# Two-block network with attention, retention, gated convolution and product-key routing

A Trainium2 kernel in Tile, and a series of changes to it. Each change is traced through the code, then its result is given.

Large linear layers split each fp32 operand into a high and a low F32R part with `split` and sum three products per layer in PSUM through `mm3`. In `block2`, `unit` runs once for each of 16 heads and two groups of 256 queries: logits go to PSUM, the softmax goes to `pr`, TensorE transposes it, and the product with the values in `vt` goes to `ao_dram`. From within each unit, `fill` issues convolution taps and the jobs `conv_g`, `conv_a` and `gate`, which leave their results in `zs_dram` and `sg_dram`. After `inner.close()` a second phase reads these DRAM buffers back, forms the two gated products `ma` and `m`, and applies `w2_out`. The waits between engines come from the recorded reads and writes of each tile, and a tile of a rotating tag waits for its slot to be released.

## The inputs

The reference program's inputs, by name, type and shape:

~~~text
x: float32 [1, 512, 1024]
meta_tokens: float32 [16, 1024]
attn_norm_g: float32 [1, 1024]
w_in: float32 [1, 1024, 3080]
fox_forget_b: float32 [1, 8]
ret_norm_g: float32 [1, 512]
w_out: float32 [1, 1024, 1024]
ffn_norm_g: float32 [1, 1024]
w_up: float32 [1, 1024, 5632]
conv_w: float32 [1, 3, 2816]
conv_b: float32 [1, 2816]
w_down: float32 [1, 2816, 1024]
final_norm_g: float32 [1024]
c_2: float32 [1, 1024]
ctx_2: float32 [1, 256, 1024]
c_ctx_2: float32 [1024]
w_mod_2: float32 [1, 1024, 6144]
b_mod_2: float32 [1, 6144]
norm1_g_2: float32 [1, 1024]
norm2_g_2: float32 [1, 1024]
w_in_2: float32 [1, 1024, 4512]
q_norm_g_2: float32 [1, 256]
w_uq_2: float32 [1, 256, 1536]
kv_norm_g_2: float32 [1, 128]
w_ukv_2: float32 [1, 128, 2048]
w_o_mla_2: float32 [1, 1024, 1024]
conv_w_2: float32 [1, 31, 1024]
conv_b_2: float32 [1, 1024]
conv_ln_g_2: float32 [1, 1024]
conv_ln_b_2: float32 [1, 1024]
w_pw_2: float32 [1, 1024, 1024]
w_out_2: float32 [1, 1024, 1024]
w_pq_2: float32 [1, 1024, 2048]
sub_keys_2: float32 [1, 8, 2, 128, 128]
u_experts_2: float32 [1, 16384, 1024]
v_experts_2: float32 [1, 16384, 1024]
final_g_2: float32 [1024]
~~~

## The kernel

This version passes the check below. Parts that the changes do not touch are left out, as marked.

~~~python
from contextlib import ExitStack
import numpy as np
import concourse.bass as bass
import concourse.tile as tile
from concourse import mybir
F32 = mybir.dt.float32
F32R = mybir.dt.float32r
BF16 = mybir.dt.bfloat16
F16 = mybir.dt.float16
I32 = mybir.dt.int32
U32 = mybir.dt.uint32
AF = mybir.ActivationFunctionType
ALU = mybir.AluOpType
AX = mybir.AxisListType
P = 128
D = 1024
KT = 8
SEQ = 512
NM = 16
NT = SEQ + NM
H1 = NT // 2
C0 = 12
NF = NT - C0
H2 = NF // 2
NCV = 15
EPS = 1e-6
NFF = 22
def f(ap):
    return ap.bitcast(F32)
class Kern:
    def __init__(self, ctx, tc, a, out):
        self.ctx, self.tc, self.nc, self.a, self.out = ctx, tc, tc.nc, a, out
        self.n = 0
        self.bg = []
        self.ssacc = {}
        self.pre = []
    def t(self, pool, shape, dt, tag, bufs=1):
        self.n += 1
        return pool.tile(shape, dt, tag=tag, name=f"{tag}_{self.n}", bufs=bufs)
    def setup(self):
        nc = self.nc
        ctx, tc = self.ctx, self.tc
        self.cp = ctx.enter_context(tc.tile_pool(name="cp", bufs=1))
        self.wp = ctx.enter_context(tc.tile_pool(name="wp", bufs=1))
        self.gp = ctx.enter_context(tc.tile_pool(name="gp", bufs=1))
        self.ident = self.const("ident", "c_ident")
        self.ones = self.t(self.cp, [P, P], F32, "ones")
        nc.vector.memset(self.ones, 1.0)
        self.zero = self.t(self.cp, [P, 8], F32, "zero")
        nc.vector.memset(self.zero, 0.0)
    def psum(self, stack, name, **tags):
        self.pp = stack.enter_context(self.tc.tile_pool(name=name, bufs=1, space=bass.MemoryType.PSUM))
        self.ptags = tags
    def pt(self, tag):
        banks, bufs = self.ptags[tag]
        return self.t(self.pp, [P, 512] if banks == 1 else [P, banks, 512], F32, "ps" + tag, bufs=bufs)
    def const(self, tag, name):
        src = self.a[name]
        t = self.t(self.cp, list(src.shape), src.dtype, tag)
        self.nc.sync.dma_start(t, src)
        return t
    def sub(self, eng, dst, x, hi):
        if eng == "pool":
            self.nc.gpsimd.tensor_tensor(dst, x, f(hi), op=ALU.subtract)
        else:
            self.nc.vector.tensor_tensor(dst, x, f(hi), op=ALU.subtract)
    def split(self, src, hi, lo, hi_eng="act", lo_eng="dve"):
        nc = self.nc
        if hi_eng == "act":
            nc.scalar.activation(hi, src, AF.Copy)
        else:
            nc.vector.tensor_copy(hi, src)
        self.sub(lo_eng, lo, src, hi)
    def prefetch(self, src, lo_eng="dve"):
        self.pre.append((src.tensor.name, src.offset, self.load_w(src, lo_eng, pre=True)))
    def load_w(self, src, lo_eng="dve", pre=False):
        if self.pre and not pre:
            name, off, w = self.pre.pop(0)
            assert (name, off) == (src.tensor.name, src.offset)
            return w
        n = 1
        for s in src.shape[1:]:
            n *= s
        assert n <= 1024
        raw = self.t(self.wp, [P, 1024], F32, "wraw", bufs=3)
        hi = self.t(self.wp, [P, 1024], F32R, "whi", bufs=2)
        lo = self.t(self.wp, [P, 1024], F32R, "wlo", bufs=2)
        shp = list(src.shape[1:])
        def v(t):
            t = t[:, :n]
            if len(shp) == 2:
                t = t.rearrange("p (a b) -> p a b", b=shp[1])
            return t
        self.nc.sync.dma_start(v(raw), src)
        self.split(raw[:, :n], hi[:, :n], lo[:, :n], lo_eng=lo_eng)
        return v(hi), v(lo)
    def mm3(self, outs, wh, wl, xh, xl, first, last):
        nc = self.nc
        for o, c in outs:
            nc.tensor.matmul(o, wh, xh[:, c], start=first, stop=False)
        for o, c in outs:
            nc.tensor.matmul(o, wh, xl[:, c], start=False, stop=False)
        for o, c in outs:
            nc.tensor.matmul(o, wl, xh[:, c], start=False, stop=last)
    def lin(self, outs, w, xh, xl, ks=None, first=True, last=True):
        wh, wl = w
        ks = ks if ks is not None else [(k, k) for k in range(wh.shape[1])]
        for i, (kw, kx) in enumerate(ks):
            self.mm3(outs, wh[:, kw], wl[:, kw], xh[:, kx], xl[:, kx],
                     first and i == 0, last and i == len(ks) - 1)
    def warm(self, fn):
        t = self.t(self.cp, [P, 1], F32, "warm")
        self.nc.scalar.activation(t, self.ones[:, :1], fn)
    def offs(self, n):
        m = 1 if n <= 512 else 2
        h = n // m
        o = [0] if h <= P else sorted(set(list(range(0, h - P + 1, P)) + [h - P]))
        return [(b, h * b, x, min(h, P)) for b in range(m) for x in o]
    def newton(self, pool, v, dst):
        nc = self.nc
        nc.scalar.activation(dst, v, AF.Sqrt)
        nc.vector.reciprocal(dst, dst)
        u = self.t(pool, [P, 8], F32, "nwu", bufs=2)[:v.shape[0], :v.shape[1]]
        nc.vector.tensor_tensor(u, v, dst, op=ALU.mult)
        nc.vector.scalar_tensor_tensor(u, u, -0.5, dst, op0=ALU.mult, op1=ALU.mult)
        nc.vector.scalar_tensor_tensor(dst, u, 1.5, dst, op0=ALU.add, op1=ALU.mult)
    def bank(self, pt, b):
        return pt[:, b] if len(pt.shape) == 3 else pt
    def ss_mm(self, ss, sq, first, last):
        o = self.offs(sq.shape[-1])
        rows, nb = o[0][3], len(o)
        c = self.bank(ss, 0)[:rows]
        if first:
            self.nc.tensor.matmul(c[:, :nb], self.ones[:, :rows], self.zero[:, :nb], start=True, stop=False)
        for i, (_, h, x, m) in enumerate(o):
            self.nc.tensor.matmul(c[:, i:i + 1], sq[:, h + x:h + x + m], self.ones[:, 0:1], start=False, stop=False)
        if last:
            self.nc.tensor.matmul(c[:, :nb], self.ones[:, :rows], self.zero[:, :nb], start=False, stop=True)
    def rstd_cols(self, ss, n, scale, pool):
        o = self.offs(n)
        v = self.t(pool, [P, 8], F32, "nwv", bufs=2)[:o[0][3], :len(o)]
        y = self.t(pool, [P, 8], F32, "nwy", bufs=2)[:o[0][3], :len(o)]
        self.nc.vector.tensor_scalar(v, self.bank(ss, 0)[:o[0][3], :len(o)], scale, EPS, op0=ALU.mult, op1=ALU.add)
        self.newton(pool, v, y)
        return y
    def row(self, dst, ps, y, n):
        nc = self.nc
        for i, (b, h, x, m) in enumerate(self.offs(n)):
            nc.tensor.matmul(self.bank(ps, b)[:, x:x + m], y[:, i:i + 1].to_broadcast([m, P]), self.ident[:m, :m],
                             start=True, stop=True)
        if n <= 512:
            nc.scalar.activation(dst, self.bank(ps, 0)[:, :n], AF.Copy)
        else:
            nc.scalar.activation(dst.rearrange("p (a b) -> p a b", a=2), ps[:, :, :n // 2], AF.Copy)
    def rstd(self, dst, ss, scale, pool):
        n = dst.shape[1]
        self.row(dst, ss, self.rstd_cols(ss, n, scale, pool), n)
    def ss_add(self, pool, ss, xk, k, n, gain=None, tag="sa", wd=NT):
# ... lines 159 to 174 left out
        if k == n - 1:
            self.ss_mm(ss, sq, False, True)
    def norm_out(self, pool, x, rs, gain, hi, lo, bias=None, nk=KT):
        nc = self.nc
        n = x.shape[2]
# ... lines 180 to 188 left out
    def bg_run(self, n):
        for _ in range(n):
            if self.bg:
                self.bg.pop(0)()
# ... lines 193 to 201 left out
            def job(e, cb=cb, dst=dst):
                raw = self.t(self.wp, [P, 1024], F32, "wraw", bufs=3)
                nc.sync.dma_start(raw, a["w_mod"][e])
                scr = self.t(pool, [P, D], BF16, "scr")
                nc.vector.scalar_tensor_tensor(scr, raw, 1.0, cb, op0=ALU.mult, op1=ALU.mult,
                                               accum_out=dst[:, e:e + 1])
            for e in range(n):
                self.bg.append(lambda e=e, job=job: job(e))
    def block1(self):
# ... lines 211 to 220 left out
        ap = stack.enter_context(tc.tile_pool(name="attn", bufs=1))
# ... lines 222 to 232 left out
        def h2(x):
            return x.rearrange("p (a b) -> p a b", a=2)
        def proj(src):
            w = self.load_w(src)
            pt = self.pt("C")
            self.lin([(pt[:, i, :H1], o2[i]) for i in range(2)], w, hh, hl)
            return pt[:, :, :H1]
# ... lines 240 to 296 left out
        fp = stack.enter_context(tc.tile_pool(name="ffn", bufs=1))
# ... lines 298 to 358 left out
    def ctx_load(self):
        t = self.t(self.gp, [P, KT, NT], F32, "X").rearrange("p a b -> p (a b)")
        h = self.t(self.gp, [P, KT * NT], F32R, "Z")
        def v(x, i):
            return x[:, KT * 256 * i:KT * 256 * (i + 1)].rearrange("p (a b) -> p a b", a=KT)
        cx = v(t, 0)
        self.nc.sync.dma_start(cx, self.a["ctxT"])
        return cx, v(h, 0), v(h, 1)
    def ctx_norm(self, pool, ctx):
        cx, ch, cl = ctx
        ss = self.pt("A")
        for k in range(KT):
            self.ss_add(pool, ss, cx[:, k], k, KT, tag="g")
        rs = self.t(pool, [P, 256], F32, "rc")
        self.rstd(rs, ss, 1.0 / D, pool)
        self.norm_out(pool, cx, rs, self.ac, ch, cl, bias=self.modc[:, 0:8])
    def ctx_proj(self, ctx):
        _, ch, cl = ctx
        self.ckr = self.t(self.cp, [P, 2, 256], F32, "ckr")
        for i, w in enumerate(("w2_ckv", "w2_kr")):
            pt = self.pt("A")
            self.lin([(pt[:, 0, :256], slice(0, 256))], self.load_w(self.a[w]), ch, cl)
            self.nc.scalar.activation(self.ckr[:, i], pt[:, 0, :256], AF.Copy)
    def mod_fin(self):
# ... lines 383 to 395 left out
        nc.vector.scalar_tensor_tensor(self.ac, modc[:, 8:16], 1.0, g1n, op0=ALU.add, op1=ALU.mult)
    def forget(self, ap, hh, hl, o2, h2):
        nc, a = self.nc, self.a
        fb = self.const("fb", "fox_forget_b")
# ... lines 400 to 425 left out
    def fox(self, ap, proj, h2, mh, ml, tt):
        nc, a = self.nc, self.a
        K = self
# ... lines 429 to 437 left out
        class Fox:
            def __init__(s):
                s.qm = K.t(ap, [P, 8, 4], F32, "qm")
                s.km = K.t(ap, [P, 4, NM], F32, "km")
                nc.gpsimd.memset(s.qm, 0.0)
                s.q, s.k = {}, {}
            def qk(s, p):
# ... lines 445 to 462 left out
                s.k[p] = (kh, kl)
            def unit(s, p, hs, tp):
                h = 2 * p + hs
                r = slice(64 * hs, 64 * hs + 64)
                qh, ql = s.q[h]
                kh, kl = s.k[p]
                vh, vl = s.v
                nb = 2 * tp + 2
                pth = K.t(ap, [P, 4, 256], F32R, "u0", bufs=2)
                ptl = K.t(ap, [P, 4, 256], F32R, "u1", bufs=2)
                pmh = K.t(ap, [NM, 256], F32R, "pmh")
                pml = K.t(ap, [NM, 256], F32R, "pml")
                nc.gpsimd.memset(f(pth[:, nb - 1, :P]), 0.0)
                nc.gpsimd.memset(f(ptl[:, nb - 1, :P]), 0.0)
                for i2 in range(2):
                    i = 2 * tp + i2
                    c = NM + P * i
                    ns = c + P
                    sp = K.pt("A")
                    cols = [(0, 0, ns)] if ns <= 512 else [(0, 0, H1), (1, H1, H1)]
                    lg = [(sp[:, b, :w], slice(x, x + w)) for b, x, w in cols]
                    for o, x in lg:
                        nc.tensor.matmul(o, qh[:, c:c + P], kh[:, x], start=True, stop=False)
                    for o, x in lg:
                        nc.tensor.matmul(o, qh[:, c:c + P], kl[:, x], start=False, stop=False)
                    for o, x in lg:
                        nc.tensor.matmul(o, ql[:, c:c + P], kh[:, x], start=False, stop=False)
                    b, _, w = cols[-1]
                    nc.tensor.matmul(sp[:, b, w - P:w], identb, mask_b, start=False, stop=False)
                    for o, x in lg:
                        nc.tensor.matmul(o, selr[:, h:h + 1].to_broadcast([P, P]), K.cc[:, x], start=False, stop=True)
                    view = sp[:, :len(cols), :w]
                    mx = K.t(ap, [P, 1], F32, "mx", bufs=4)
                    nc.vector.tensor_reduce(mx, view, op=ALU.max, axis=AX.XY, negate=True)
                    pr = K.t(ap, [P, NT], F32, "pr", bufs=2)
                    sm = K.t(ap, [P, 1], F32, "smx", bufs=4)
                    nc.scalar.activation(pr[:, :ns].rearrange("p (a b) -> p a b", a=len(cols)), view, AF.Exp,
                                         bias=mx, accum_out=sm)
                    nc.vector.reciprocal(sm, sm)
                    nc.vector.tensor_scalar(pr[:, :ns], pr[:, :ns], sm, None, op0=ALU.mult)
                    tq = K.pt("B")
                    for j in range(i + 1):
                        cj = tt[j + 1][0]
                        nc.tensor.transpose(tq[:, j * P:j * P + P], pr[:, cj:cj + P], K.ident)
                    cs = slice(i2 * P, i2 * P + P)
                    K.split(tq[:, :(i + 1) * P].rearrange("p (a b) -> p a b", b=P), pth[:, :i + 1, cs], ptl[:, :i + 1, cs])
                    tm = K.pt("B")
                    nc.tensor.transpose(tm[:NM, :P], pr[:, :NM], K.ident)
                    K.split(tm[:NM, :P], pmh[:, cs], pml[:, cs])
                op = K.pt("B")[:, :256]
                vs = slice(P * p, P * p + P)
                for n_, (x, y) in enumerate(((vh, pmh), (vh, pml), (vl, pmh))):
                    nc.tensor.matmul(op, x[:NM, 0, vs], y, start=n_ == 0, stop=False)
                for j in range(nb):
                    for n_, (x, y) in enumerate(((vh, pth), (vh, ptl), (vl, pth))):
                        nc.tensor.matmul(op, x[:, j + 1, vs], y[:, j], start=False, stop=j == nb - 1 and n_ == 2)
                c = slice(4 + 256 * tp, 260 + 256 * tp)
                K.split(op[r], mh[r, 4 + p, c], ml[r, 4 + p, c])
            def meta(s):
                K.fox_meta(ap, s.qm, s.km, s.v[0], s.v[1], mh, ml)
# ... lines 523 to 564 left out
    def retention(self, ap, proj, vproj, h2, g_ret, mh, ml, tt):
# ... lines 566 to 587 left out
        sgm = self.t(ap, [P, 4, 4], F32, "sgm")
        def finish(o, n, sg, h):
            sq = self.t(ap, [P, 512], F32, "nt", bufs=2)[:, :n]
            nc.scalar.activation(sq, o, AF.Square)
            ss = self.pt("B")
            self.ss_mm(ss, sq, True, True)
            rs = self.t(ap, [P, 512], F32, "rs")[:, :n]
            self.rstd(rs, ss, 1.0 / P, ap)
            return rs
        def head(h):
# ... lines 598 to 629 left out
            for j in (0, 2, 3, 4, 1):
# ... lines 631 to 636 left out
                for b, q0, n in pieces:
# ... lines 638 to 650 left out
                    self.split(sd[:nj, :n], sh[:nj, :n], sl[:nj, :n], lo_eng="pool")
                    o = op[:, 0, :4] if b == 0 else op[:, 1, q0 - NM:]
                    for n_, (x, y) in enumerate(((rvh, sh), (rvh, sl), (rvl, sh))):
                        nc.tensor.matmul(o, x[:nj, j, vs], y[:nj, :n], start=j == 0 and n_ == 0,
                                         stop=(j == 1 or b == 0) and n_ == 2)
            nc.scalar.activation(om[:, h], op[:, 0, :4], AF.Copy)
            prg = proj(a["w_rg"][h])
            sg = self.t(ap, [P, NT], F32, "pr", bufs=2)
            nc.scalar.activation(h2(sg), prg, AF.Silu)
            nc.gpsimd.tensor_copy(sgm[:, h], sg[:, C0:NM])
            o = op[:, 1]
            rs = finish(o, 512, None, h)
            nc.vector.scalar_tensor_tensor(rs, rs, g_ret[:, h:h + 1], sg[:, NM:], op0=ALU.mult, op1=ALU.mult)
            mx = self.t(ap, [P, 512], F32, "nt", bufs=2)
            nc.vector.tensor_tensor(mx, o, rs, op=ALU.mult)
            self.split(mx, mh[:, h, 4:], ml[:, h, 4:])
        return head
    def block2(self, res, r1, r2):
        nc, a, tc = self.nc, self.a, self.tc
        x = res[:, :, 4:NF]
        qg = self.const("qg", "q_norm_g")
        kg = self.const("kg", "kv_norm_g")
# ... lines 673 to 677 left out
        bi = inner.enter_context(tc.tile_pool(name="bi", bufs=1))
        self.psum(inner, "psb", A=(2, 2), B=(1, 2), C=(1, 1), F=(1, 1))
        cw = self.t(bi, [P, KT, 31], F32, "cw2")
        nc.sync.dma_start(cw, a["conv_w_2"])
        hh = self.t(self.gp, [P, KT, NT], F32R, "X")[:, :, :SEQ]
        hl = self.t(self.gp, [P, KT, NT], F32R, "Z")[:, :, :SEQ]
        KC = SEQ + 256
        kb = [self.t(bi, [P, 4, KC], F32R, f"kb{i}") for i in range(2)]
        pt0 = self.t(bi, [P, 12, 256], F32R, "pt0")
        self.norm_out(bi, x, r2, self.a1, hh, hl, bias=mod[:, 0:8])
        xs = self.xs_dram
        nc.scalar.dma_start(xs, x)
        yt = self.t(self.gp, [P, KT * NT], F32R, "Y")
        zs = self.zs_dram
        pts = [(pt0[:, :6], pt0[:, 6:]), (yt[:, 0:1536].rearrange("p (a b) -> p a b", a=6), yt[:, 1536:3072].rearrange("p (a b) -> p a b", a=6))]
        lat = slice(0, SEQ)
        def proj(src):
            w = self.load_w(src)
            pt = self.pt("A")
            self.lin([(pt[:, 0], lat)], w, hh, hl)
            return pt[:, 0]
        pl = proj(a["w2_ckv"])
        pc = self.ckr[:, 0]
        sq = self.t(bi, [P, KC], F32, "pr", bufs=3)
        nc.scalar.activation(sq[:, lat], pl, AF.Square)
        nc.scalar.activation(sq[:, SEQ:], pc, AF.Square)
        ss = self.pt("A")
        self.ss_mm(ss, sq, True, True)
        rs = self.t(bi, [P, KC], F32, "pr", bufs=3)
        self.rstd(rs, ss, 1.0 / P, bi)
        ckv = self.t(bi, [P, KC], F32, "ckv")
# ... lines 709 to 711 left out
        ckl = self.t(bi, [P, KC], F32R, "ckl")
        self.split(ckv, ckh, ckl)
        c4 = self.t(bi, [P, SEQ], F32, "qh", bufs=2)
        nc.sync.dma_start(c4, a["c_c4"])
        s4 = self.t(bi, [P, SEQ], F32, "ql", bufs=2)
        nc.sync.dma_start(s4, a["c_s4"])
        pt = proj(a["w2_kr"])
        pt2 = proj(a["w2_krs"])
        kr = self.t(bi, [P, KC], F32, "pr", bufs=3)
        t1 = self.t(bi, [P, NT], F32, "nt", bufs=2)[:, :SEQ]
        nc.vector.tensor_tensor(kr[:, :SEQ], pt, c4, op=ALU.mult)
        nc.vector.tensor_tensor(t1, pt2, s4, op=ALU.mult)
        nc.vector.tensor_tensor(kr[:, :SEQ], kr[:, :SEQ], t1, op=ALU.add)
        nc.scalar.activation(kr[:, SEQ:], self.ckr[:, 1], AF.Copy)
        for i in range(2):
            for x_, r in ((0, slice(64, 128)), (1, slice(0, 64))):
                self.split(kr[r], kb[i][r, 2 * x_], kb[i][r, 2 * x_ + 1])
        cq = self.t(bi, [P, 2, SEQ], F32, "cq")
        ss = self.pt("B")
# ... lines 731 to 738 left out
        for e in range(2):
            nc.vector.scalar_tensor_tensor(cq[:, e], cq[:, e], qg[:, e:e + 1], rs, op0=ALU.mult, op1=ALU.mult)
            self.split(cq[:, e], cqh[:, e], cql[:, e])
        cse = [self.t(bi, [P, SEQ], F32, f"cs{x}") for x in range(2)]
        for x_ in range(2):
            nc.sync.dma_start(cse[x_], a["c_cs"][:, x_])
        taps = []
        def conv_g(ct):
            w = self.load_w(a["w2_conv"][8 + ct])
            pg = self.pt("F")
            self.lin([(pg, lat)], w, hh, hl)
            y = self.t(bi, [P, SEQ + 30], F32, "y", bufs=2)
            nc.gpsimd.memset(y[:, :15], 0.0)
            nc.gpsimd.memset(y[:, 15 + SEQ:], 0.0)
            nc.scalar.activation(y[:, 15:15 + SEQ], pg, AF.Sigmoid)
            ys[ct] = y
        def conv_a(ct):
            w = self.load_w(a["w2_conv"][ct])
            pa = self.pt("F")
            self.lin([(pa, lat)], w, hh, hl)
            y = ys[ct]
            nc.vector.tensor_tensor(y[:, 15:15 + SEQ], pa, y[:, 15:15 + SEQ], op=ALU.mult)
            zc = self.t(bi, [P, SEQ], F32, "z", bufs=2)
            zp = self.t(bi, [P, 2, SEQ], F32, "zp")
            def tap(i):
                for j in range(2 * i, min(2 * i + 2, NCV)):
                    if j == 0:
                        nc.vector.tensor_scalar(zc, y[:, :SEQ], cw[:, ct, 0:1], cb[:, ct:ct + 1], op0=ALU.mult, op1=ALU.add)
                    else:
                        nc.vector.scalar_tensor_tensor(zc, y[:, j:j + SEQ], cw[:, ct, j:j + 1], zc, op0=ALU.mult, op1=ALU.add)
                for j in range(NCV + 2 * i, min(NCV + 2 * i + 2, 31)):
                    zj = zp[:, 0] if j == NCV else zp[:, 1]
                    nc.gpsimd.tensor_tensor(zj, y[:, j:j + SEQ], cw[:, ct, j:j + 1].to_broadcast([P, SEQ]), op=ALU.mult)
                    if j > NCV:
                        nc.gpsimd.tensor_tensor(zp[:, 0], zp[:, 0], zj, op=ALU.add)
                if i == 7:
                    nc.gpsimd.tensor_tensor(zc, zc, zp[:, 0], op=ALU.add)
                    nc.gpsimd.dma_start(zs[:, ct], zc)
            for i in range(8):
                taps.append(lambda i=i: tap(i))
        def small_w(src, n, tag):
            raw = self.t(bi, [P, n], F32, tag + "r")
            nc.sync.dma_start(raw.rearrange("p (a b) -> p a b", b=src.shape[-1]) if len(src.shape) == 3 else raw, src)
            hi = self.t(bi, [P, n], F32R, tag + "h")
            lo = self.t(bi, [P, n], F32R, tag + "l")
            self.split(raw, hi, lo)
            return hi, lo
        vt = [self.t(bi, [P, 6, P], F32R, f"v{i}") for i in range(2)]
        qs = {}
        def prep_k(p):
            wkh, wkl = small_w(a["w2_uk"][p], P, "wk")
            pk = self.pt("A")
            o = [(pk[:, i, :384], slice(384 * i, 384 * i + 384)) for i in range(2)]
            self.mm3(o, wkh, wkl, ckh, ckl, True, True)
            for hs in range(2):
                r = slice(64 * hs, 64 * hs + 64)
                v = [kb[p % 2][r, 2 * hs + y].rearrange("p (a b) -> p a b", a=2) for y in range(2)]
                self.split(pk[r, :, :384], v[0], v[1])
        def prep(h):
            p, hs = h // 2, h % 2
            r = slice(64 * hs, 64 * hs + 64)
            wqh, wql = small_w(a["w2_uq"][h], 256, "wq")
            pq = self.pt("C")
            for e in range(2):
                self.mm3([(pq, lat)], wqh[:, e * P:e * P + P], wql[:, e * P:e * P + P],
                         cqh[:, e], cql[:, e], e == 0, e == 1)
            qf = self.t(bi, [P, NT], F32, "nt", bufs=2)[:, :SEQ]
            nc.vector.tensor_tensor(qf, pq, cse[hs], op=ALU.mult)
            qh = self.t(bi, [P, SEQ], F32R, "qh", bufs=2)
            ql = self.t(bi, [P, SEQ], F32R, "ql", bufs=2)
            self.split(qf, qh, ql)
            qs[h] = (qh, ql)
            if hs == 0:
                prep_k(p)
            wv = self.t(bi, [P, 64], F32, "wv", bufs=2)
            nc.sync.dma_start(wv, a["w2_uv"][p][:, r])
            pv = self.pt("C")
            for s_ in range(6):
                nc.tensor.matmul(pv[:, s_ * 64:s_ * 64 + 64], ckv[:, s_ * P:s_ * P + P], wv, start=True, stop=True)
            self.split(pv[:, :384].rearrange("p (a b) -> p a b", a=6), vt[hs][:, :, :64], vt[hs][:, :, 64:])
        def unit(h, qq):
            p, hs = h // 2, h % 2
            r = slice(64 * hs, 64 * hs + 64)
            qh, ql = qs[h]
            v = vt[hs]
            kh, kl = kb[p % 2][:, 2 * hs], kb[p % 2][:, 2 * hs + 1]
            pth, ptl = pts[qq]
            for i2 in range(2):
                c = (2 * qq + i2) * P
                sp = self.pt("A")
                o = [(sp[:, b, :384], slice(384 * b, 384 * b + 384)) for b in range(2)]
                self.mm3(o, qh[:, c:c + P], ql[:, c:c + P], kh, kl, True, True)
                view = sp[:, :, :384]
                mx = self.t(bi, [P, 1], F32, "mx", bufs=4)
                nc.vector.tensor_reduce(mx, view, op=ALU.max, axis=AX.XY, negate=True)
                pr = self.t(bi, [P, KC], F32, "pr", bufs=3)
                sm = self.t(bi, [P, 1], F32, "smx", bufs=4)
                nc.scalar.activation(pr.rearrange("p (a b) -> p a b", a=2), view, AF.Exp, bias=mx, accum_out=sm)
                nc.vector.reciprocal(sm, sm)
                nc.vector.tensor_scalar(pr, pr, sm, None, op0=ALU.mult)
                cs_ = slice(i2 * P, i2 * P + P)
                for b in range(2):
                    tp = self.pt("B")[:, :384]
                    for j in range(3):
                        nc.tensor.transpose(tp[:, j * P:j * P + P], pr[:, (3 * b + j) * P:(3 * b + j + 1) * P],
                                            self.ident)
                    jj = slice(3 * b, 3 * b + 3)
                    self.split(tp.rearrange("p (a b) -> p a b", a=3), pth[:, jj, cs_], ptl[:, jj, cs_])
                fill(1, i2)
            op = self.pt("C")[:, :256]
            for s_ in range(6):
                nc.tensor.matmul(op, v[:, s_], pth[:, s_], start=s_ == 0, stop=s_ == 5)
                if s_ < 5:
                    nc.tensor.matmul(op[:64], v[:, s_, :64], ptl[:, s_], start=False, stop=False)
                if s_ == 0:
                    nc.tensor.matmul(op[:64], v[:, 5, :64], ptl[:, 5], start=False, stop=False)
            cq_ = slice(256 * qq, 256 * qq + 256)
            rc = self.t(bi, [P, 256], F32, "rc", bufs=2)
            nc.scalar.activation(rc[r], op[64:], AF.Copy)
            nc.vector.tensor_tensor(rc[r], op[:64], rc[r], op=ALU.add)
            nc.sync.dma_start(self.ao_dram[r, p, cq_], rc[r])
        def gate(e):
            w = self.load_w(a["w2_gate"][e], lo_eng="pool")
            pg = self.pt("F")
            self.lin([(pg, lat)], w, hh, hl)
            sg = self.t(bi, [P, NT], F32, "nt", bufs=2)[:, :SEQ]
            nc.scalar.activation(sg, pg, AF.Copy)
            nc.scalar.dma_start(self.sg_dram[:, e], sg)
        ys = {}
        jobs = []
        for ct in range(8):
            jobs += [lambda ct=ct: conv_g(ct), lambda ct=ct: conv_a(ct), lambda ct=ct: gate(2 * ct),
                     lambda ct=ct: gate(2 * ct + 1)]
        def fill(nt, nj):
            for q, n in ((taps, nt), (jobs, nj)):
                for _ in range(n):
                    if q:
                        q.pop(0)()
        prep(0)
        fill(0, 2)
        for h in range(16):
            unit(h, 0)
            if h + 1 < 16:
                prep(h + 1)
            unit(h, 1)
        fill(99, 99)
        inner.close()
        self.prefetch(a["w2_omla"][0])
        bc = inner.enter_context(tc.tile_pool(name="bc", bufs=1))
        self.psum(inner, "psc", A=(1, 6), B=(1, 2))
        ma = self.t(bc, [P, KT, SEQ], F32, "ma")
        z = self.t(self.gp, [P, KT, NT], F32, "Y")[:, :, :SEQ]
        nc.gpsimd.dma_start(z, zs)
        ss = self.pt("B")
        for k in range(KT):
            nc.tensor.matmul(ss, self.ones, z[:, k], start=k == 0, stop=k == KT - 1)
        aoh = self.t(self.gp, [P, KT, NT], F32R, "X")[:, :, :SEQ]
        aol = self.t(self.gp, [P, KT, NT], F32R, "Z")[:, :, :SEQ]
        for k in range(KT):
            xe = self.t(bc, [P, SEQ], F32, "xe", bufs=3)
            nc.sync.dma_start(xe, self.ao_dram[:, k])
            self.split(xe, aoh[:, k], aol[:, k])
        mu = self.t(bc, [P, SEQ], F32, "mu")
        nc.scalar.activation(mu, ss, AF.Copy, scale=1.0 / D)
        ss = self.pt("B")
        for k in range(KT):
            nc.vector.tensor_tensor(z[:, k], z[:, k], mu, op=ALU.subtract)
            self.ss_add(bc, ss, z[:, k], k, KT)
        rs = self.t(bc, [P, SEQ], F32, "rs")
        self.rstd(rs, ss, 1.0 / D, bc)
        yh = self.t(bc, [P, KT, SEQ], F32R, "yh")
        yl = self.t(bc, [P, KT, SEQ], F32R, "yl")
        for k in range(KT):
            tmp = self.t(bc, [P, NT], F32, "nt", bufs=2)[:, :SEQ]
            nc.vector.tensor_tensor(tmp, z[:, k], rs, op=ALU.mult)
            nc.scalar.activation(tmp, tmp, AF.Silu, scale=lng[:, k:k + 1], bias=lnb[:, k:k + 1])
            self.split(tmp, yh[:, k], yl[:, k], lo_eng="pool")
        def gated(g, e, w_, parts):
            sg = self.t(bc, [P, SEQ], F32, "sg", bufs=2)
            nc.sync.dma_start(sg, self.sg_dram[:, 8 * g + e])
            nc.scalar.activation(sg, sg, AF.Sigmoid)
            w = self.load_w(a[w_][e])
            py = self.pt("A")
            for i, (xh, xl) in enumerate(parts):
                n = xh.shape[1]
                self.lin([(py, lat)], w, xh, xl, ks=[(n * i + k, k) for k in range(n)], first=i == 0,
                         last=i == len(parts) - 1)
            return py, sg
        for e in range(KT):
            py, sg = gated(0, e, "w2_omla", [(aoh, aol)])
            nc.vector.tensor_tensor(ma[:, e], py, sg, op=ALU.mult)
        mh = self.t(bc, [P, KT, SEQ], F32R, "mh")
        ml = self.t(bc, [P, KT, SEQ], F32R, "ml")
        self.warm(AF.Sqrt)
        for e in range(KT):
            py, sg = gated(1, e, "w2_pw", [(yh, yl)])
            m = self.t(bc, [P, SEQ], F32, "m", bufs=2)
            nc.vector.tensor_tensor(m, py, sg, op=ALU.mult)
            nc.vector.tensor_tensor(m, m, ma[:, e], op=ALU.add)
            self.split(m, mh[:, e], ml[:, e])
        ss = self.pt("B")
        x2 = self.t(self.gp, [P, KT, NT], F32, "Y")[:, :, :SEQ]
        for e in range(KT):
            w = self.load_w(a["w2_out"][e])
            xe = self.t(bc, [P, SEQ], F32, "xe", bufs=3)
            nc.sync.dma_start(xe, xs[:, e])
            nc.vector.scalar_tensor_tensor(xe, xe, self.g_fin[:, e:e + 1], r1, op0=ALU.mult, op1=ALU.mult)
            pt = self.pt("A")
            self.lin([(pt, lat)], w, mh, ml)
            nc.vector.scalar_tensor_tensor(x2[:, e], pt, mod[:, 16 + e:17 + e], xe, op0=ALU.mult, op1=ALU.add)
            self.ss_add(bc, ss, x2[:, e], e, KT)
        self.prefetch(a["w2_pq"][0])
        self.prefetch(a["w2_pq"][1])
        rs = self.t(self.cp, [P, NF], F32, "rsg")[:, :SEQ]
        self.rstd(rs, ss, 1.0 / D, bc)
        inner.close()
        return x2, rs
    def dump(self, h, l, pool):
        nc = self.nc
        for k in range(KT):
            t = self.t(pool, [P, SEQ], F32, "dump", bufs=2)
            nc.vector.tensor_tensor(t, f(h[:, k]), f(l[:, k]), op=ALU.add)
            nc.sync.dma_start(self.out[:, k * SEQ:(k + 1) * SEQ], t)
    def route(self, pa, h2h, h2l, gd, fill):
        nc, a = self.nc, self.a
        lat = slice(0, SEQ)
        TG = 8
        TB = 64
        iob = self.t(pa, [P, 16], F32, "io16")
        nc.gpsimd.dma_start(iob, a["c_iota16"])
        iof = self.t(pa, [P, P], F32, "iof")
        nc.gpsimd.dma_start(iof, a["c_iota"])
        ior = self.t(pa, [P, P, TG], F16, "ior")
        nc.gpsimd.tensor_copy(ior, iof[:, :, None].to_broadcast([P, P, TG]))
        best = self.t(pa, [P, 4, 8, 16], F32, "best")
        ee = [self.t(pa, [P, 4, 8, 16], F32, f"e{x}") for x in range(2)]
        def top16(src, n, v, ix, tag):
            s2 = self.t(pa, [P, n], F32, tag, bufs=2)
            nc.vector.max(v[:, 0:8], src)
            nc.vector.max_index(ix[:, 0:8], v[:, 0:8], src)
            nc.vector.match_replace(s2, v[:, 0:8], src, -3.0e38)
            nc.vector.max(v[:, 8:16], s2)
            nc.vector.max_index(ix[:, 8:16], v[:, 8:16], s2)
        for h in range(8):
            tv, tif = [], []
            for p in range(2):
                w = self.load_w(a["w2_pq"][2 * h + p], lo_eng="pool")
                sk = self.t(pa, [P, P], F32, "sk", bufs=2)
                nc.sync.dma_start(sk, a["sub_keys"][2 * h + p])
                pt = self.pt("Q")
                self.lin([(pt, lat)], w, h2h, h2l)
                qf = self.t(pa, [P, NT], F32, "nt", bufs=2)[:, :SEQ]
                nc.scalar.activation(qf, pt, AF.Copy)
                sc = self.pt("S")
                for i in range(4):
                    nc.tensor.matmul(sc[:, i * P:i * P + P], qf[:, i * P:i * P + P], sk, start=True, stop=True)
                v = self.t(pa, [P, 4, 16], F32, f"tv{p}", bufs=2)
                ix = self.t(pa, [P, 4, 16], U32, f"ti{p}", bufs=2)
# ... lines 997 to 1003 left out
            for i in range(4):
# ... lines 1005 to 1007 left out
                top16(cand.rearrange("p a b -> p (a b)"), 256, best[:, i, h], ci[:, i], "c2")
            fill(2)
            for p in range(2):
                sel = self.t(pa, [P, 4, 16], U32, "sel", bufs=2)
                if p == 0:
                    nc.vector.tensor_scalar(sel, ci, 4, None, op0=ALU.logical_shift_right)
                else:
                    nc.vector.tensor_scalar(sel, ci, 15, None, op0=ALU.bitwise_and)
                sf = self.t(pa, [P, 4, 16], F32, "sf", bufs=2)
                nc.vector.tensor_copy(sf, sel)
                eq = self.t(pa, [P, P * TB], F32, "gs", bufs=2)[:, :1024].rearrange("p (a b c) -> p a b c", a=4, b=16)
                nc.vector.tensor_tensor(eq.rearrange("p a b c -> p (a b) c"),
                                        sf.rearrange("p a b -> p (a b)")[:, :, None].to_broadcast([P, 64, 16]),
                                        iob[:, None, :].to_broadcast([P, 64, 16]), op=ALU.is_equal)
                nc.gpsimd.tensor_tensor(eq, eq, tif[p][:, :, None, :].to_broadcast([P, 4, 16, 16]), op=ALU.mult)
                nc.vector.tensor_reduce(ee[p][:, :, h], eq, op=ALU.add, axis=AX.X)
        g = self.t(pa, [P, 4, 8, 16], F32, "gate")
        gv = g.rearrange("p a b c -> p (a b) c")
        bv = best.rearrange("p a b c -> p (a b) c")
        nc.vector.tensor_tensor(gv, bv, bv[:, :, 0:1].to_broadcast([P, 32, 16]), op=ALU.subtract)
        nc.scalar.activation(g, g, AF.Exp)
        sm = self.t(pa, [P, 32, 1], F32, "gsm")
        nc.vector.tensor_reduce(sm, gv, op=ALU.add, axis=AX.X)
        nc.vector.reciprocal(sm, sm)
        nc.vector.tensor_tensor(gv, gv, sm.to_broadcast([P, 32, 16]), op=ALU.mult)
        tr = []
        for x in (ee[0], ee[1], g):
# ... lines 1035 to 1039 left out
        for x in range(2):
            d = self.t(pa, [P, SEQ], F16, f"e16{x}")
            nc.scalar.activation(d, tr[x], AF.Copy)
            e16.append(d)
        gt = self.t(pa, [P, NT], F32, "nt", bufs=2)[:, :SEQ]
        nc.scalar.activation(gt, tr[2], AF.Copy, scale=1024.0)
        ghi = self.t(pa, [P, SEQ], F16, "ghi")
        nc.vector.tensor_copy(ghi, gt)
        glo = self.t(pa, [P, SEQ], F16, "glo")
        nc.vector.tensor_tensor(glo, gt, ghi, op=ALU.subtract)
        for tb in range(SEQ // TB):
            gs = self.t(pa, [P, P * TB], F32, "gs", bufs=2).rearrange("p (a b) -> p a b", b=TB)
            for tg in range(0, TB, TG):
                c = slice(tb * TB + tg, tb * TB + tg + TG)
                def bc(x):
                    return x[:, None, c].to_broadcast([P, P, TG])
                if tg % 32 == 0:
                    fill(1)
                oa = self.t(pa, [P, P, TG], F16, "oa", bufs=2)
                oh = self.t(pa, [P, P, TG], F16, "oh", bufs=3)
# ... lines 1060 to 1076 left out
    def peer(self, x, rs):
# ... lines 1078 to 1080 left out
        gd = nc.dram_tensor("g_dram", [8, P, P, 64], F32, kind="Internal").ap()
        sd = nc.dram_tensor("s_dram", [P, P, SEQ], F32, kind="Internal").ap()
        NSP = self.nsp
        stack = ExitStack()
        pa = stack.enter_context(tc.tile_pool(name="pa", bufs=1))
# ... lines 1086 to 1093 left out
        def ucol(pool, j):
            w = self.load_w(a["w2_u"][j], lo_eng="pool" if j < NSP else "dve")
            pt = self.pt("U")
            self.lin([(pt, lat)], w, h2h, h2l)
            s = self.t(pool, [P, SEQ], F32, "s", bufs=2)
            nc.scalar.activation(s, pt, AF.Gelu)
            return s
        todo = list(range(NSP))
        def fill(n):
            for _ in range(n):
                if todo:
                    j = todo.pop(0)
                    nc.scalar.dma_start(sd[j], ucol(pa, j))
# ... lines 1107 to 1110 left out
        pb = stack.enter_context(tc.tile_pool(name="pb", bufs=1))
        self.psum(stack, "pse", U=(1, 3), V=(1, 4), N=(1, 1))
        acc = self.t(pb, [P, KT, SEQ], F32, "acc")
        GJ = 4
# ... lines 1115 to 1155 left out
def wtile(w, m=P):
    k, e = w.shape
    return np.ascontiguousarray(w.reshape(k // P, P, e // m, m).transpose(2, 1, 0, 3))
def wcols(w):
    k, e = w.shape
    return np.ascontiguousarray(w.reshape(k // P, P, e).transpose(1, 0, 2))
def cols(v):
    return np.ascontiguousarray(v.reshape(-1, P).T)
def consts():
# ... lines 1165 to 1181 left out
    c["c_rep"] = np.tile(np.eye(NM, dtype=np.float32), (1, 8))
# ... lines 1183 to 1190 left out
    ang = np.tile(ang, (4, 1))
# ... lines 1192 to 1203 left out
def consts2():
# ... lines 1205 to 1211 left out
    c["c_c4"] = np.tile(cc, (4, 1))
    c["c_s4"] = np.tile(ss, (4, 1))
# ... lines 1214 to 1217 left out
def prep2(x, o):
# ... lines 1219 to 1236 left out
    o["w2_kr"] = wcols(np.tile(kr, (1, 4)))
    o["w2_krs"] = wcols(np.tile(kr[:, swap], (1, 4)))
# ... lines 1239 to 1262 left out
def prep(x):
    x = {k: np.asarray(v) for k, v in x.items()}
    o = consts()
    h = np.concatenate([x["meta_tokens"], x["x"][0]], 0)
    o["hT"] = np.ascontiguousarray(h.T.reshape(KT, P, NT).transpose(1, 0, 2))
    o["attn_norm_g"] = cols(x["attn_norm_g"][0])
    o["ret_norm_g"] = cols(x["ret_norm_g"][0])
    o["ffn_norm_g"] = cols(x["ffn_norm_g"][0])
    o["final_norm_g"] = cols(x["final_norm_g"])
    o["fox_forget_b"] = np.ascontiguousarray(x["fox_forget_b"].reshape(8, 1))
    o["conv_w"] = np.ascontiguousarray(x["conv_w"][0].reshape(3, NFF, P).transpose(2, 1, 0))
    o["conv_b"] = cols(x["conv_b"][0])
    w = x["w_in"][0]
    rq, rk, rv, rg, fq, fk, fv, ff = np.split(w, [256, 512, 1024, 1536, 2048, 2560, 3072], axis=1)
    def halves(m):
        return np.ascontiguousarray(m.reshape(D, 4, 2, 32).transpose(0, 2, 1, 3).reshape(D, 256))
    o["w_rq"] = wtile(halves(rq))
    o["w_rk"] = wtile(halves(rk))
    o["w_rv"] = wcols(rv)
    o["w_rg"] = wtile(rg)
    o["w_fq"] = wtile(fq)
    o["w_fk"] = wtile(fk)
    o["w_fv"] = wcols(fv)
    o["w_ff"] = wcols(ff)
    o["w_out"] = wtile(x["w_out"][0])
    o["w_up"] = wtile(x["w_up"][0])
    o["w_down"] = wtile(x["w_down"][0])
    prep2(x, o)
    return o
def program(tc, a, out, dbg=None):
    with ExitStack() as ctx:
# ... lines 1294 to 1296 left out
        k.xs_dram = tc.nc.dram_tensor("xs_dram", [P, KT, SEQ], F32, kind="Internal").ap()
        k.sg_dram = tc.nc.dram_tensor("sg_dram", [P, 16, SEQ], F32, kind="Internal").ap()
        k.ao_dram = tc.nc.dram_tensor("ao_dram", [P, KT, SEQ], F32, kind="Internal").ap()
        k.zs_dram = tc.nc.dram_tensor("zs_dram", [P, KT, SEQ], F32, kind="Internal").ap()
# ... lines 1301 to 1313 left out
def kernel(**inputs):
# ... lines 1315 to 1318 left out
    aps = {k: nc.dram_tensor(k, v.shape, mybir.dt.from_np(v.dtype), kind="ExternalInput").ap()
           for k, v in arrays.items()}
    out = nc.dram_tensor("out_0_dram", [P, KT * SEQ], F32, kind="ExternalOutput").ap()
# ... lines 1322 to 1327 left out
~~~

## The check

Each version is built for the chip and then run in the instruction-level simulator with its race detector on. The run must end, and the outputs must be finite and agree with the reference within bounds. A version can fail by a data race (a PSUM bank conflict among them), a semaphore race, a deadlock, NaN or inf, wrong values, a read of memory that it has not written, or a refusal by the build. The simulator fills memory that was never written with NaN and refuses most reads of bytes that still belong to an earlier tile. Tile gives a tile its slot at its first write; tiles of one tag take their slots in the order in which the code first writes them, while other ready work may be reordered; a deadlock over slots is found when the kernel is built.

## Change 1, to the kernel above

~~~diff
--- before.py
+++ after.py
@@ -23,6 +23,8 @@
 NF = NT - C0
 H2 = NF // 2
 NCV = 15
+NGA = 2
+NGB = 3
 EPS = 1e-6
 NFF = 22
 def f(ap):
@@ -773,6 +775,10 @@
                         nc.gpsimd.tensor_tensor(zp[:, 0], zp[:, 0], zj, op=ALU.add)
                 if i == 7:
                     nc.gpsimd.tensor_tensor(zc, zc, zp[:, 0], op=ALU.add)
+                    if ct == 0:
+                        nc.gpsimd.tensor_copy(zsum, zc)
+                    else:
+                        nc.gpsimd.tensor_tensor(zsum, zsum, zc, op=ALU.add)
                     nc.gpsimd.dma_start(zs[:, ct], zc)
             for i in range(8):
                 taps.append(lambda i=i: tap(i))
@@ -865,10 +871,12 @@
             nc.scalar.activation(sg, pg, AF.Copy)
             nc.scalar.dma_start(self.sg_dram[:, e], sg)
         ys = {}
+        zsum = self.t(self.cp, [P, NF], F32, "rsg")[:, :SEQ]
         jobs = []
         for ct in range(8):
-            jobs += [lambda ct=ct: conv_g(ct), lambda ct=ct: conv_a(ct), lambda ct=ct: gate(2 * ct),
-                     lambda ct=ct: gate(2 * ct + 1)]
+            jobs += [lambda ct=ct: conv_g(ct), lambda ct=ct: conv_a(ct)]
+            jobs += [lambda: gate(gates.pop(0)), (lambda: gate(gates.pop(0))) if ct < NGA else (lambda: None)]
+        gates = list(range(16))
         def fill(nt, nj):
             for q, n in ((taps, nt), (jobs, nj)):
                 for _ in range(n):
@@ -876,6 +884,7 @@
                         q.pop(0)()
         prep(0)
         fill(0, 2)
+        fill(4, 2)
         for h in range(16):
             unit(h, 0)
             if h + 1 < 16:
@@ -883,21 +892,13 @@
             unit(h, 1)
         fill(99, 99)
         inner.close()
-        self.prefetch(a["w2_omla"][0])
         bc = inner.enter_context(tc.tile_pool(name="bc", bufs=1))
         self.psum(inner, "psc", A=(1, 6), B=(1, 2))
         ma = self.t(bc, [P, KT, SEQ], F32, "ma")
         z = self.t(self.gp, [P, KT, NT], F32, "Y")[:, :, :SEQ]
         nc.gpsimd.dma_start(z, zs)
         ss = self.pt("B")
-        for k in range(KT):
-            nc.tensor.matmul(ss, self.ones, z[:, k], start=k == 0, stop=k == KT - 1)
-        aoh = self.t(self.gp, [P, KT, NT], F32R, "X")[:, :, :SEQ]
-        aol = self.t(self.gp, [P, KT, NT], F32R, "Z")[:, :, :SEQ]
-        for k in range(KT):
-            xe = self.t(bc, [P, SEQ], F32, "xe", bufs=3)
-            nc.sync.dma_start(xe, self.ao_dram[:, k])
-            self.split(xe, aoh[:, k], aol[:, k])
+        nc.tensor.matmul(ss, self.ones, zsum, start=True, stop=True)
         mu = self.t(bc, [P, SEQ], F32, "mu")
         nc.scalar.activation(mu, ss, AF.Copy, scale=1.0 / D)
         ss = self.pt("B")
@@ -912,7 +913,7 @@
             tmp = self.t(bc, [P, NT], F32, "nt", bufs=2)[:, :SEQ]
             nc.vector.tensor_tensor(tmp, z[:, k], rs, op=ALU.mult)
             nc.scalar.activation(tmp, tmp, AF.Silu, scale=lng[:, k:k + 1], bias=lnb[:, k:k + 1])
-            self.split(tmp, yh[:, k], yl[:, k], lo_eng="pool")
+            self.split(tmp, yh[:, k], yl[:, k])
         def gated(g, e, w_, parts):
             sg = self.t(bc, [P, SEQ], F32, "sg", bufs=2)
             nc.sync.dma_start(sg, self.sg_dram[:, 8 * g + e])
@@ -925,13 +926,19 @@
                          last=i == len(parts) - 1)
             return py, sg
         for e in range(KT):
-            py, sg = gated(0, e, "w2_omla", [(aoh, aol)])
+            py, sg = gated(1, e, "w2_pw", [(yh, yl)])
             nc.vector.tensor_tensor(ma[:, e], py, sg, op=ALU.mult)
         mh = self.t(bc, [P, KT, SEQ], F32R, "mh")
         ml = self.t(bc, [P, KT, SEQ], F32R, "ml")
         self.warm(AF.Sqrt)
+        aoh = self.t(self.gp, [P, KT, NT], F32R, "X")[:, :, :SEQ]
+        aol = self.t(self.gp, [P, KT, NT], F32R, "Z")[:, :, :SEQ]
+        for k in range(0, KT, 2):
+            xe = self.t(self.wp, [P, 1024], F32, "wraw", bufs=3).rearrange("p (a b) -> p a b", a=2)
+            nc.sync.dma_start(xe, self.ao_dram[:, k:k + 2])
+            self.split(xe, aoh[:, k:k + 2], aol[:, k:k + 2])
         for e in range(KT):
-            py, sg = gated(1, e, "w2_pw", [(yh, yl)])
+            py, sg = gated(0, e, "w2_omla", [(aoh, aol)])
             m = self.t(bc, [P, SEQ], F32, "m", bufs=2)
             nc.vector.tensor_tensor(m, py, sg, op=ALU.mult)
             nc.vector.tensor_tensor(m, m, ma[:, e], op=ALU.add)
~~~

The change sums conv outputs into `zsum`, swaps the `w2_pw` and `w2_omla` passes, delays loading `aoh` and `aol`, and issues gates from a `gates` list. Two things are to be checked: whether every slice of `sg_dram` that `gated` reads has been written by a `gate` call, and whether `zsum` can take the `rsg` slot without waiting on a tile still to be read.

`gates` holds 0 to 15, and every `gate` call takes its index with `gates.pop(0)`. Each of the eight `ct` values queues one such call. The second entry is a `gate` only where `ct < NGA`, with `NGA = 2`, and is `lambda: None` for the other six. That makes 8 + 2 = 10 calls, so indices 0 to 9 are stored. `NGB` is read nowhere, and after `fill(99, 99)` the indices 10 to 15 are still in the list.

`gated(1, e, "w2_pw", ...)` now runs in the first loop and loads `self.sg_dram[:, 8 * g + e]`, which is slice 8 + `e`. Slices 8 and 9 exist. At `e` = 2 the DMA reads slice 10 of `sg_dram`, all 128 by 512 elements of it never written and so NaN. The later `w2_omla` loop needs only slices 0 to 7.

`zsum` is first written in `tap` at `i == 7` for `ct == 0` and last read by `nc.tensor.matmul(ss, self.ones, zsum, ...)`, ahead of the next printed `rsg` tile, `rs`. Earlier `rsg` tiles lie in lines left out; whatever the slot held, it cannot supply the six missing slices, so the load meets NaN.

Verdict: it produces NaN or inf.

Result: the version produced NaN or inf.

~~~text
NonfiniteError: sg_dram has 65536 nan elements, 100%
~~~

## Change 2, to the kernel above

~~~diff
--- before.py
+++ after.py
@@ -783,7 +783,11 @@
             lo = self.t(bi, [P, n], F32R, tag + "l")
             self.split(raw, hi, lo)
             return hi, lo
-        vt = [self.t(bi, [P, 6, P], F32R, f"v{i}") for i in range(2)]
+        vt = [[self.t(bi, [P, 6, P], F32R, f"v{x}{i}") for x in "hl"] for i in range(2)]
+        for i in range(2):
+            rz = slice(64 - 64 * i, P - 64 * i)
+            nc.gpsimd.memset(f(vt[i][0][:, :, rz]), 1.0)
+            nc.gpsimd.memset(f(vt[i][1][:, :, rz]), 0.0)
         qs = {}
         def prep_k(p):
             wkh, wkl = small_w(a["w2_uk"][p], P, "wk")
@@ -815,12 +819,13 @@
             pv = self.pt("C")
             for s_ in range(6):
                 nc.tensor.matmul(pv[:, s_ * 64:s_ * 64 + 64], ckv[:, s_ * P:s_ * P + P], wv, start=True, stop=True)
-            self.split(pv[:, :384].rearrange("p (a b) -> p a b", a=6), vt[hs][:, :, :64], vt[hs][:, :, 64:])
+            self.split(pv[:, :384].rearrange("p (a b) -> p a b", a=6), vt[hs][0][:, :, r], vt[hs][1][:, :, r])
         def unit(h, qq):
             p, hs = h // 2, h % 2
             r = slice(64 * hs, 64 * hs + 64)
+            rz = slice(64 - 64 * hs, P - 64 * hs)
             qh, ql = qs[h]
-            v = vt[hs]
+            vh, vl = vt[hs]
             kh, kl = kb[p % 2][:, 2 * hs], kb[p % 2][:, 2 * hs + 1]
             pth, ptl = pts[qq]
             for i2 in range(2):
@@ -832,10 +837,7 @@
                 mx = self.t(bi, [P, 1], F32, "mx", bufs=4)
                 nc.vector.tensor_reduce(mx, view, op=ALU.max, axis=AX.XY, negate=True)
                 pr = self.t(bi, [P, KC], F32, "pr", bufs=3)
-                sm = self.t(bi, [P, 1], F32, "smx", bufs=4)
-                nc.scalar.activation(pr.rearrange("p (a b) -> p a b", a=2), view, AF.Exp, bias=mx, accum_out=sm)
-                nc.vector.reciprocal(sm, sm)
-                nc.vector.tensor_scalar(pr, pr, sm, None, op0=ALU.mult)
+                nc.scalar.activation(pr.rearrange("p (a b) -> p a b", a=2), view, AF.Exp, bias=mx)
                 cs_ = slice(i2 * P, i2 * P + P)
                 for b in range(2):
                     tp = self.pt("B")[:, :384]
@@ -847,22 +849,19 @@
                 fill(1, i2)
             op = self.pt("C")[:, :256]
             for s_ in range(6):
-                nc.tensor.matmul(op, v[:, s_], pth[:, s_], start=s_ == 0, stop=s_ == 5)
-                if s_ < 5:
-                    nc.tensor.matmul(op[:64], v[:, s_, :64], ptl[:, s_], start=False, stop=False)
-                if s_ == 0:
-                    nc.tensor.matmul(op[:64], v[:, 5, :64], ptl[:, 5], start=False, stop=False)
+                for n_, (u, v) in enumerate(((vh, pth), (vh, ptl), (vl, pth))):
+                    nc.tensor.matmul(op, u[:, s_], v[:, s_], start=s_ == 0 and n_ == 0, stop=s_ == 5 and n_ == 2)
             cq_ = slice(256 * qq, 256 * qq + 256)
             rc = self.t(bi, [P, 256], F32, "rc", bufs=2)
-            nc.scalar.activation(rc[r], op[64:], AF.Copy)
-            nc.vector.tensor_tensor(rc[r], op[:64], rc[r], op=ALU.add)
+            nc.vector.reciprocal(rc[r], op[rz])
+            nc.vector.tensor_tensor(rc[r], op[r], rc[r], op=ALU.mult)
             nc.sync.dma_start(self.ao_dram[r, p, cq_], rc[r])
         def gate(e):
-            w = self.load_w(a["w2_gate"][e], lo_eng="pool")
+            w = self.load_w(a["w2_gate"][e])
             pg = self.pt("F")
             self.lin([(pg, lat)], w, hh, hl)
             sg = self.t(bi, [P, NT], F32, "nt", bufs=2)[:, :SEQ]
-            nc.scalar.activation(sg, pg, AF.Copy)
+            nc.scalar.activation(sg, pg, AF.Sigmoid)
             nc.scalar.dma_start(self.sg_dram[:, e], sg)
         ys = {}
         jobs = []
@@ -916,7 +915,6 @@
         def gated(g, e, w_, parts):
             sg = self.t(bc, [P, SEQ], F32, "sg", bufs=2)
             nc.sync.dma_start(sg, self.sg_dram[:, 8 * g + e])
-            nc.scalar.activation(sg, sg, AF.Sigmoid)
             w = self.load_w(a[w_][e])
             py = self.pt("A")
             for i, (xh, xl) in enumerate(parts):
~~~

The change moves softmax normalisation after the value product, using constant columns in split `vt` tiles for the denominator, and moves the gate sigmoid from `gated` to `gate`. Two things are to be checked: whether `op[rz]` holds, for every head, the sum of the weights applied in `op[r]`, and whether each gate value passes through the sigmoid exactly once.

`vt[i][0]` gets 1.0 and `vt[i][1]` gets 0.0 in columns `slice(64 - 64 * i, P - 64 * i)`, once, before any `prep`. `prep` later writes only columns `r`, the other 64, so the constants survive all 16 heads, and `unit` computes the same `rz` from `hs`. The loop issues 6 × 3 = 18 matmuls into all 128 rows of `op`, with one `start` and one `stop`. Rows `r` sum `vh`·`pth` + `vh`·`ptl` + `vl`·`pth`. Rows `rz` sum 1·`pth` + 1·`ptl` + 0·`pth` over the same 768 keys, which is the sum of the exponentials per query.

`reciprocal` puts 1/`op[rz]` into `rc[r]`, 64 partitions away, as VectorE already did for odd heads when it read `op[:64]` into `rc[r]`, and the product with `op[r]` has one PSUM and one SBUF input, within the limit of one PSUM tensor input that the Trainium skill's page on PSUM gives VectorE. The maximum is still subtracted through `bias=mx`, so each query has a term of 1 and the divisor is at least about 1.

`gate` applies `AF.Sigmoid` once for each `e` from 0 to 15. `gated` no longer has an activation and its callers multiply by the loaded `sg` directly, so the count is one.

Verdict: it passes the check.

Result: the version passed the check.

## Change 3, on top of change 2

~~~diff
--- before.py
+++ after.py
@@ -837,7 +837,10 @@
                 mx = self.t(bi, [P, 1], F32, "mx", bufs=4)
                 nc.vector.tensor_reduce(mx, view, op=ALU.max, axis=AX.XY, negate=True)
                 pr = self.t(bi, [P, KC], F32, "pr", bufs=3)
-                nc.scalar.activation(pr.rearrange("p (a b) -> p a b", a=2), view, AF.Exp, bias=mx)
+                sm = self.t(bi, [P, 1], F32, "smx", bufs=4)
+                nc.scalar.activation(pr.rearrange("p (a b) -> p a b", a=2), view, AF.Exp, bias=mx, accum_out=sm)
+                nc.vector.reciprocal(sm, sm)
+                nc.vector.tensor_scalar(pr, pr, sm, None, op0=ALU.mult)
                 cs_ = slice(i2 * P, i2 * P + P)
                 for b in range(2):
                     tp = self.pt("B")[:, :384]
~~~

The change restores the row sum `sm` and the scaling of `pr` by its reciprocal before the transposes, keeping the later division by `op[rz]`. Two things are to be checked: whether `op[r]` times the reciprocal of `op[rz]` equals the softmax output when `pr` is already scaled, and whether the transposes read `pr` only after the in-place scaling.

Each row of `pr` is one query, and `accum_out=sm` gives one sum of exponentials per row. The `tensor_scalar` multiplies the row by the reciprocal of that sum, a constant for the query. After the transposes the query is a column of `pth` and `ptl`, so every product in that column of `op`, in rows `r` and in rows `rz` alike, carries the same factor. `op[rz]` now sums weights that already add to 1 up to rounding, and its reciprocal is 1 up to rounding. In `op[r]` times that reciprocal the factor cancels, and the result is the softmax-weighted value.

The order on `pr` runs activation, `tensor_scalar` in place, then six `nc.tensor.transpose` reads of 128 columns each. The `tensor_scalar` is the last recorded writer of the whole tile, so TensorE waits for it on VectorE. It in turn waits for `reciprocal(sm, sm)`, which waits for the activation that fills `sm`.

`sm` has four slots of tag `smx`, and both of its readers sit in the same pass of the `i2` loop. No slot is held across passes, and both places hold.

Verdict: it passes the check.

Result: the version passed the check.
